# A change to a kernel

A Trainium2 kernel in raw Bass. Each change is traced through the code before it is run; then its result is given, and at the end why.

## The inputs

From the reference program:

~~~python
D_MODEL = 1024
BATCH = 1
SEQ = 256
DEPTH = 2
DEC_BATCH = 8
DEC_SEQ = 4
PAST_LEN = 1024
PAGE_SIZE = 128
N_AB = (DEPTH + 1) // 2
N_C = DEPTH // 2
MLA_HEADS = 8
Q_LORA = 384
KV_LORA = 256
NOPE_DIM = 64
ROPE_DIM = 32
QK_DIM = NOPE_DIM + ROPE_DIM
V_DIM = 64
ROPE_THETA = 10000.0
Q_BLOCK = 128
GLA_HEADS = 4
GLA_DK = 128
GLA_DV = 128
GLA_GATE_RANK = 16
GLA_TAU = 16.0
GLA_CHUNK = 64
S5_GROUP = 16
S5_GROUPS = D_MODEL // S5_GROUP
S5_STATE = 64
DT_MIN = 0.001
DT_MAX = 0.1
D_FF = 4 * D_MODEL
PLE_DIM = 256
EPS = 1e-6
IN_SPLITS = (Q_LORA, KV_LORA, ROPE_DIM, GLA_HEADS * GLA_DK, GLA_HEADS * GLA_DK,
             GLA_HEADS * GLA_DV, GLA_GATE_RANK, GLA_HEADS * GLA_DV)
IN_AB = sum(IN_SPLITS)
MIX_AB = MLA_HEADS * V_DIM + GLA_HEADS * GLA_DV
kernel_name = 'mla_gla_s5_hybrid_step'
~~~

The reference program's inputs, by name, type and shape:

~~~text
x_prompt: float32 [1, 256, 1024]
x_sample: float32 [8, 4, 1024]
cache_ckv: float32 [1, 80, 128, 256]
cache_kpe: float32 [1, 80, 128, 32]
state_gla: float32 [1, 8, 4, 128, 128]
state_s5_re: float32 [1, 8, 64, 64]
state_s5_im: float32 [1, 8, 64, 64]
page_table: int32 [8, 8]
p_prompt: float32 [2, 1, 256, 256]
p_sample: float32 [2, 8, 4, 256]
g_norm_ab: float32 [1, 1024]
w_in_ab: float32 [1, 1024, 2736]
g_qlat: float32 [1, 384]
w_uq: float32 [1, 384, 768]
g_kvlat: float32 [1, 256]
w_ukv: float32 [1, 256, 1024]
g_qh: float32 [1, 96]
g_kh: float32 [1, 96]
w_gla_a2: float32 [1, 16, 512]
b_gla_a: float32 [1, 512]
g_gla_o: float32 [1, 128]
w_out_ab: float32 [1, 1024, 1024]
g_norm_c: float32 [1, 1024]
s5_a_re: float32 [1, 64, 64]
s5_a_im: float32 [1, 64, 64]
s5_log_dt: float32 [1, 64]
s5_b_re: float32 [1, 64, 64, 16]
s5_b_im: float32 [1, 64, 64, 16]
s5_c_re: float32 [1, 64, 16, 64]
s5_c_im: float32 [1, 64, 16, 64]
s5_d: float32 [1, 1024]
w_glu: float32 [1, 1024, 2048]
g_norm_mlp: float32 [2, 1024]
w_up: float32 [2, 1024, 4096]
w_down: float32 [2, 4096, 1024]
g_norm_ple: float32 [2, 1024]
w_ple_gate: float32 [2, 1024, 1024]
w_ple_proj: float32 [2, 256, 1024]
~~~

## The kernel

This version passes the check below. Parts that the changes do not touch are left out, as marked.

~~~python
from contextlib import ExitStack
import numpy as np
import concourse.bass as bass
from concourse import mybir
F32 = mybir.dt.float32
F32R = mybir.dt.float32r
I32 = mybir.dt.int32
ALU = mybir.AluOpType
ACT = mybir.ActivationFunctionType
AX = mybir.AxisListType
P = 128
D, DB = 1024, 8
TP, NS, TS = 256, 8, 4
TN = NS * TS
T = TP + TN
H, NOPE, ROPE, VD = 8, 64, 32, 64
# ... lines 17 to 25 left out
FB = 32
SB = 32
J = TP // TS + NS
JP = TP // TS
EPS = 1e-6
SCALE = float(QK) ** -0.5
RING = 5
WUK = 32 + 256 + 32 + 256
# ... lines 34 to 48 stand in the diff
HI_ORDER = (1, 3, 2, 0)
def lay(sizes):
    at, out = 0, {}
    for name, n in sizes:
# ... lines 53 to 58 left out
PARAM, NPARAM = lay([("g_ab", 8), ("g_mlp0", 8), ("g_ple0", 8), ("g_mlp1", 8), ("g_ple1", 8),
                     ("g_qlat", 3), ("g_kvlat", 2), ("g_qh", 1), ("g_kh", 1), ("g_kpe", 1), ("g_o", 1),
                     ("s5_d", 32), ("g_s5", 32), ("a_re", 32), ("a_im", 32), ("log_dt", 32)])
AB, NAB = lay([("wuq", QB * H * QK), ("wuk", KB * WUK), ("wuv", KB * 512), ("cqn", QB * T), ("ckvn", KB * T),
# ... lines 63 to 65 left out
S5A, NS5 = lay([("Bre", SB * 128), ("Bim", SB * 128), ("Cre", SB * 5 * 32), ("Cim", SB * 5 * 32), ("room", 512), ("toep", SB * 128),
                ("a2", FB * T), ("coef", 20 * 32)])
NARENA = max(NAB, NS5)
class Groups:
    def __init__(self):
        self.of = {}
        self.order = {"main": 0, "side": 0}
        self.freed = [0] * 8
    def add(self, name, kind, readers=1, bank=None):
        n = self.order[kind]
        if bank is None:
            bank = n % 4 + (4 if kind == "side" else 0)
        self.of[name] = (kind, bank, n + 1, self.freed[bank], readers)
# ... lines 79 to 85 stand in the diff
    main = lambda name, r=1: g.add(name, "main", r)
    side(("ss", 0))
    for n in ("cq0", "cq1", "cq2"):
        main(n, 2)
# ... lines 90 to 180 left out
    for L in range(2):
        if L == 1:
# ... lines 183 to 192 left out
                    g.add(("y5", i), "side", 4, 4 + turn % 4)
                    turn += 1
            for n in range(8):
# ... lines 196 to 222 stand in the diff
def program(nc, ins, outs):
    g = plan()
    ctx = ExitStack()
    with ctx:
        sb = lambda name, n, dt=F32: ctx.enter_context(nc.sbuf_tensor(name, [P, n], dt))
        sem = lambda name: ctx.enter_context(nc.semaphore(name))
        shared = [(f"ring{i}", UNIT) for i in range(RING)] + [("nT", DB * T), ("pT", 2 * T), ("hT", DB * T), ("sq", 4 * T), ("arena", NARENA)]
        with ExitStack() as names:
            inside, used = ([("a2hi", FB * T)] + [(f"hi{i}", UNIT) for i in range(HI[3])] + [("nhi", DB * T), ("phi", 2 * T), ("up1_lo", DB * T)]), S5A["Bre"][0]
            assert used == 0
            used = sum(size for _, size in inside)
            inside += [("between", S5A["a2"][0] - used), ("a2lo", FB * T)]
            assert inside[-2][1] > 0
            split = {n: names.enter_context(nc.sbuf_tensor(f"{n}_split", [P, size], F32R)) for n, size in shared[:-1] + inside}
        with ExitStack() as names:
            inside = [("before", sum(size for _, size in shared[:-1]) + AB["temp"][0])] + [(f"in_hi{i}", UNIT) for i in range(HI[0])] + [("in_nhi", DB * T)]
            assert HI[0] * UNIT <= AB["temp"][1]
            for n, size in inside:
# ... lines 241 to 247 stand in the diff
            inside, used = [("glu_before", sum(size for _, size in shared[:-1]))], 0
            for n, size, at in (("glu_nhi", DB * T, 0), ("glu_hi0", UNIT, S5A["Bim"][0]), ("glu_hi1", UNIT, S5A["Cre"][0]), ("glu_hi2", UNIT, S5A["Cim"][0])):
                if at > used:
                    inside.append((f"{n}_gap", at - used))
                inside.append((n, size))
                used = at + size
            for n, size in inside:
                split[n] = names.enter_context(nc.sbuf_tensor(f"{n}_split", [P, size], F32R))
        with ExitStack() as names:
            inside, used = [("pages_before", sum(size for _, size in shared[:-1]))], 0
            for n in ("wuk", "pages"):
                at, size = AB[n]
                inside += [(f"{n}_gap", at - used), (f"{n}_lo", size)]
                used = at + size
            for n, size in inside:
                split[n] = names.enter_context(nc.sbuf_tensor(f"{n}_split", [P, size], F32R))
        whole = {n: sb(n, size) for n, size in shared}
        ring = [whole[f"ring{i}"] for i in range(RING)]
        nT, pT, hT, sq, arena = (whole[n] for n in ("nT", "pT", "hT", "sq", "arena"))
        rs = sb("rs", T)
# ... lines 268 to 275 left out
        def view(buf, offset, size, **shape):
            v = buf[:, offset:offset + size]
            if shape:
                keys = list(shape)
                v = v.rearrange("p (" + " ".join(keys) + ") -> p " + " ".join(keys), **{k: shape[k] for k in keys})
            return v
# ... lines 282 to 284 left out
        prm = lambda name, **s: view(par, *PARAM[name], **s)
        bc = lambda ap, shape: ap.broadcast_to(shape)
        by_step = lambda ap: ap.rearrange("p (i j) -> p j i", i=TS)
        h3 = view(hT, 0, DB * T, b=DB, t=T)
        n3 = view(nT, 0, DB * T, b=DB, t=T)
# ... lines 290 to 308 left out
        S = ab("S", k=NPG, b=NS, c=32)
# ... lines 310 to 340 left out
        at = kto
# ... lines 342 to 373 left out
        Cre, Cim = s5("Cre", s=SB, i=5, c=32), s5("Cim", s=SB, i=5, c=32)
        toep = s5("toep", s=SB, i=4, c=32)
        a2 = s5("a2", f=FB, t=T)
        to0, a20, b0 = S5A["toep"][0], S5A["a2"][0], S5A["Bre"][0]
        braw = [view(arena, to0 + 512 * i, 512, s=SB, c=16) for i in range(2)]
        craw = [view(arena, to0 + 1024 + 512 * i, 512, s=SB, c=16) for i in range(2)]
        cur = [view(arena, to0 + 2048 + 512 * i, 512, s=SB, c=16) for i in range(2)]
        t16 = [view(arena, to0 + 3072 + 512 * i, 512, s=SB, c=16) for i in range(2)]
        a2hi = view(split["a2hi"], 0, FB * T, f=FB, t=T)
        a2lo = view(split["a2lo"], 0, FB * T, f=FB, t=T)
# ... lines 384 to 389 left out
        up_nhi = view(split["up_nhi"], 0, DB * T, b=DB, t=T)
        def phase(v):
            if v < NIN:
                return 0, HI[0], "in_hi"
            if v < NIN + NUP:
                return NIN, HI[1], "up_hi"
# ... lines 396 to 403 stand in the diff
            return split[f"{name}{HI_ORDER[slot] if name == 'hi' else slot}"]
# ... lines 405 to 410 stand in the diff
        rcos, rsin, mag = (view(arena, to + SB * JP * i, SB * JP, s=SB, j=JP) for i in range(3))
        rt = [view(arena, to + SB * JP * 2 + 1024 * i, 1024) for i in range(2)]
        vs0 = to + 3 * SB * JP
        vs = view(arena, vs0, 512, r=2, s=SB, b=NS)
        fin0 = vs0 + 512
        fin = view(arena, fin0, 64, r=2, s=SB)
# ... lines 417 to 430 left out
        cf = lambda i: coef[:, 32 * i:32 * (i + 1)]
        def sems(names):
            return [sem(n) for n in names.split()]
        (const_in, params_in, w_in, lin_in, p_in0, p_in1, kpe_in, table_in, wukT_in, s5raw_in, x0_in, out_done) = sems("const_in params_in w_in lin_in p_in0 p_in1 kpe_in table_in wukT_in s5raw_in x0_in  out_done")
        main_ready, side_ready, sumsq_step, atto_half = sems("main_ready side_ready sumsq_step atto_half")
        dve_step, act_step = sems("dve_step act_step")
        (ones_set, gr_gate, ga_one, value_ones, qbd_zero, s5_zero, toep_zero, sq_ready, n_ready, cqn_ready, ckvn_ready, kpeg_ready, kpe_squared, kper_ready, qh_ready, kh_ready,
# ... lines 438 to 440 left out
         hi_ready, unit_split, n_hi, n_split, a_hi, a_split, p_hi, p_split, gate_ready, pool_step, rotation_ready, turned_back, d_ready, x_ready, samples_in, wfin_ready, x_again, glu_first, squares_added, a_squared, first_squares, first_half, q_hi, q_placed, wuk_hi_ready, wuk_split, page_hi, page_split, first_split) = sems(
# ... lines 442 to 463 left out
        def result(eng, name):
            kind, bank, n = g.of[name][:3]
            eng.wait_ge(main_ready if kind == "main" else side_ready, n)
            return PS[bank]
        def bank_of(name):
            return evacuated[g.of[name][1]]
        def copied(eng, name, n=None):
            _, bank, _, before, readers = g.of[name]
            eng.wait_ge(evacuated[bank], before + (readers if n is None else n))
        def unit_done(u):
            n = UNITS[u]
            last = {"cq01": "cq1", "cq2kv0": "ckv0", "kv1x": "kpe"}.get(n)
            if last is None:
                if n[:2] in ("gq", "gk", "gr"):
                    last = (n[:2], 2 * int(n[2]) + 1)
                elif n[:2] == "gv":
                    last = ("gv", int(n[2]), 2)
                elif n[:3] == "out":
# ... lines 482 to 487 stand in the diff
                    last = ("proj", int(n[4]), 7)
                elif n[:4] == "gate":
                    last = ("gate", int(n[4]), 2 * int(n[6:]) + 1)
                else:
                    last = ("glu_g", int(n[3:]))
            return g.of[last][2]
        def value_pages(eng, page, which, done):
            for n in which:
                eng.dma_start(value_page(n)[:, 0:256], ins["ckv"][bass.ds(page(n), 1)].rearrange("o p n -> (o p) n")).then_inc(done, 16)
# ... lines 497 to 503 left out
        def _(sp):
            half = DB * T // 2
            for i in range(2):
                sp.dma_start(hT[:, half * i:half * i + half], ins["x"][:, half * i:half * i + half]).then_inc(x_in[i], 16)
            sp.dma_start(par[:, :], ins["param"]).then_inc(params_in, 16)
            def weights(lo, hi):
                for u in range(lo, hi):
                    if U["out2"] <= u <= U["up0_0"]:
                        sp.wait_ge(main_ready, g.of["ol0"][2])
                    elif u >= RING:
                        sp.wait_ge(main_ready, unit_done(u - RING))
# ... lines 515 to 517 left out
            def page_pairs(lo, hi):
                for p in range(lo, hi):
                    if p >= 4:
                        sp.wait_ge(side_ready, g.of[("kb", p - 4)][2])
# ... lines 522 to 524 left out
            first = U["out2"]
# ... lines 526 to 547 left out
        def _(pool):
# ... lines 549 to 575 left out
            pool.wait_ge(main_ready, g.of[("k", H - 1)][2])
            pool.wait_ge(wuk_hi_ready, 2)
            for cols in (slice(32, 288), slice(320, WUK)):
                pool.tensor_tensor(wuk_lo[:, :, cols], wuk[:, :, cols], as_whole(wuk_hi[:, :, cols]), ALU.subtract).then_inc(wuk_split, 1)
# ... lines 580 to 582 left out
            pool.wait_ge(main_ready, g.of[("att", H - 1)][2])
# ... lines 584 to 603 left out
            pool.wait_ge(main_ready, g.of["ol0"][2])
# ... lines 605 to 609 left out
            for i, n in enumerate(("b_re", "b_im")):
                pool.dma_start(arena[:, to0 + 512 * i:to0 + 512 * i + 512], ins[n]).then_inc(s5raw_in, 16)
            for i, n in enumerate(("c_re", "c_im")):
                pool.dma_start(arena[:, to0 + 1024 + 512 * i:to0 + 1536 + 512 * i], ins[n]).then_inc(s5raw_in, 16)
# ... lines 614 to 625 stand in the diff
                ins.then_inc(pool_step, 1)
                pool.wait_ge(pool_step, step[0])
            tt = lambda o, x, y, op: link(pool.tensor_tensor(o, x, y, op))
# ... lines 629 to 659 left out
            pool.wait_ge(main_ready, g.of[("proj", 0, 7)][2])
# ... lines 661 to 667 left out
        def _(pe):
            def bank(name):
                _, b, _, before, _ = g.of[name]
# ... lines 671 to 675 left out
            def unit(name):
                u = U[name]
                pe.wait_ge(unit_in[u % RING], 16 * (u // RING + 1))
                return ring[u % RING]
# ... lines 680 to 697 left out
            def split_unit(name):
                u = U[name]
                v = SPLITS.index(u)
                pe.wait_ge(unit_split, v + 1)
                return hi_part(v), lo_parts[u % RING]
            def project_split(name, w, col, width, rhs, wait=None, blocks=DB, last=True, first=True):
                ps = bank(name) if first else PS[g.of[name][1]]
                which = range(blocks) if isinstance(blocks, int) else blocks
                wh, wl = (x[:, 0:which.stop * width].rearrange("p (k n) -> p k n", n=width) for x in w)
                for k in which:
                    if wait:
                        wait(k)
                    xh, xl = rhs(k)
                    pe.matmul(ps[:, 0:T], wh[:, k, col:col + P], xh, start=first and k == which[0], stop=False)
                    pe.matmul(ps[:, 0:T], wh[:, k, col:col + P], xl, start=False, stop=False)
                    mm = pe.matmul(ps[:, 0:T], wl[:, k, col:col + P], xh, start=False, stop=last and k == which[-1])
                if last:
                    ready(mm, name)
            nsplit = lambda k: (nhi[:, k], nlo[:, k])
            up1_split = lambda k: (nhi[:, k], up1_lo[:, k])
            up_split = lambda k: (up_nhi[:, k], up_lo[:, k])
# ... lines 719 to 721 left out
            def up_first_units(L, rhs, use):
                for last in range(2):
                    for u in range(2):
                        w = split_unit(f"up{L}_{u}")
                        for c in range(2):
                            project_split(("up", L, 2 * u + c), w, P * c, 256, rhs, split_wait(use) if u == c == 0 else None,
                                          blocks=range(7, 8) if last else range(7), first=last == 0, last=last == 1)
                    if not last:
                        sumsq_of_two(1 + 3 * L)
            def project(name, w, col, m, width, rhs, wait=None, base=0, off=0, blocks=DB, last=True, first=True):
                ps = bank(name) if first else PS[g.of[name][1]]
                which = range(blocks) if isinstance(blocks, int) else blocks
                wv = w[:, off:off + which.stop * width].rearrange("p (k n) -> p k n", n=width)
                for k in which:
                    if wait:
                        wait(k)
                    mm = pe.matmul(ps[base:base + m, 0:T], wv[:, k, col:col + m], rhs(k), start=first and k == which[0], stop=last and k == which[-1])
                if last:
                    ready(mm, name)
# ... lines 741 to 892 left out
            def page_products(out, p, j, k, cols, start, stop):
                hi, lo = pages_hi[:, p % 4, j, k], pages_lo[:, p % 4, j, k]
# ... lines 895 to 1088 left out
            def mlp(L):
                if L == 1:
                    up_first_units(1, up1_split, 3)
                    for u in range(2, 16):
                        w = split_unit(f"up{L}_{u}")
                        for c in range(2):
                            project_split(("up", L, 2 * u + c), w, P * c, 256, up1_split)
                    for i in range(8):
# ... lines 1097 to 1120 stand in the diff
                        for k in range(4):
                            blk = 4 * (first + k) + s
                            pe.matmul(banks[k][32 * k:32 * k + 32, P * s:P * s + P], bm[:, blk, 3], cm[:, blk, 0:4].rearrange("p i c -> p (i c)"),
                                      start=s == 0 and bm is Bre, stop=False, skip_group_check=True)
                if first == 0:
                    pe.wait_ge(d_ready, 2)
                for s in range(4):
                    for k in range(4):
                        mm = pe.matmul(banks[k][32 * k:32 * k + 32, P * s:P * s + 32], ident[0:32, 0:32], diag_d[0:32, 4 * (first + k) + s],
                                       start=False, stop=s == 3, skip_group_check=True)
                        if s == 3:
                            ready(mm, ("G", first + k))
# ... lines 1133 to 1138 left out
            def shifted(i):
                ps = bank(("u", i))
                b = 4 * (i // 4)
                pe.wait_ge(h_gated, b + 4)
                for t in range(TS):
                    mm = pe.matmul(ps[32 * t:32 * t + 32, 0:4 * J], ident[:, 32 * (i % 4):32 * (i % 4) + 32],
                                   h3[:, b:b + 4, J * t:J * t + J], start=True, stop=True, skip_group_check=True)
                ready(mm, ("u", i))
            def ple(L):
                if L == 1:
# ... lines 1149 to 1152 left out
                    project_split(("gate", L, 0), w, 0, 256, nsplit, split_wait(4), blocks=range(7), last=False)
                    sumsq_of_two(5)
                    project_split(("gate", L, 0), w, 0, 256, nsplit, split_wait(4), blocks=range(7, 8), first=False)
# ... lines 1156 to 1162 left out
                wp = unit(f"proj{L}")
                for i in range(8):
                    project(("proj", L, i), wp, P * i, P, D, lambda k: p3[:, k], blocks=2)
                    if i == 0:
                        sumsq_of_two(2)
# ... lines 1168 to 1186 stand in the diff
            sumsq_part(3, 7)
            b_turned(14)
            b_turned(15)
            for i in range(9, 12):
# ... lines 1191 to 1228 left out
            def glu_pieces(i, lo, hi, wait=None):
                w = hi_part(SPLITS.index(U[f"glu{i}"])), lo_parts[U[f"glu{i}"] % RING]
                for name, col in (("glu_a", 0), ("glu_g", P)):
                    project_split((name, i), w, col, 256, glu_split, wait, blocks=range(lo, hi), last=hi == DB, first=lo == 0)
# ... lines 1233 to 1242 left out
        def _(act):
# ... lines 1244 to 1249 left out
                for b in range(DB):
                    square(k, b)
            def h_final(k, b):
# ... lines 1253 to 1259 stand in the diff
                h_final(k, b)
                slot = b % 4
                if k in LATE and b >= 4:
                    act.wait_ge(squares_added, 3 * LATE.index(k) + b // 2 - 1)
                    slot = 2 + b % 2
                elif b >= 4:
                    act.wait_ge(sumsq_step, b - 3)
                act.activation(sq3[:, slot], h3[:, b], ACT.Square).then_inc(sq_ready, 1)
            def gained_hi(k, b, gain, to=nhi):
                h_final(k, b)
                act.activation(to[:, b], h3[:, b], ACT.Copy, scale=gain[:, b:b + 1]).then_inc(n_hi, 1)
            def rsqrt(out, name, rows=P, scale=1.0, width=T):
                ps = result(act, name)
                link(act.activation(out, ps[0:rows, 0:width], ACT.Ln, scale=scale, bias=eps[0:rows, :]))
                act.activation(out, out, ACT.Exp, scale=-0.5).then_inc(bank_of(name), 1)
            def table_with_exp_and_ln():
                act.add_instruction(mybir.InstLoadActFuncSet(name=nc.get_next_instruction_name(), act_func_set_id=6, engine=mybir.EngineType.Activation))
            parts = [0]
            def hi_unit(u):
# ... lines 1279 to 1289 stand in the diff
            table_with_exp_and_ln()
            act.wait_ge(ones_set, 5)
            for b in range(DB):
                h_final(0, b)
                act.activation(n3[:, b], h3[:, b], ACT.Square).then_inc(sq_ready, 1)
            hi_unit(0)
            rsqrt(rs[:, :], ("ss", 0))
            act.wait_ge(unit_in[1], 16)
            for b in range(DB):
                act.wait_ge(n_ready, b + 1)
                act.activation(in_nhi[:, b], n3[:, b], ACT.Copy).then_inc(n_hi, 1)
# ... lines 1301 to 1305 left out
            for i, n in enumerate(("cq0", "cq1", "cq2", "ckv0", "ckv1")):
                in_ahead(("cq01", "cq01", "cq2kv0", "cq2kv0", "kv1x")[i])
                ps = result(act, n)
                act.activation(sqlat[:, i], ps[:, 0:T], ACT.Square).then_inc(bank_of(n), 1)
# ... lines 1310 to 1322 left out
            for i in range(GH):
                in_ahead("gv1")
                if i == 0:
                    act.wait_ge(kpe_in, 16 * NS * NPG)
                    act.activation(kpesq.rearrange("p g k -> p (g k)"), ab("kpe"), ACT.Square).then_inc(ckpe_squared, 1)
# ... lines 1328 to 1442 left out
            for h in range(GH):
                ps = result(act, ("go", h))
                act.activation(dT[:, h], ps[:, 0:T], ACT.Square).then_inc(bank_of(("go", h)), 1)
# ... lines 1446 to 1456 left out
            squared_keys(24, 30)
            weights(0)
            squared_keys(30, NP)
# ... lines 1460 to 1469 stand in the diff
                    if before:
                        before(i)
                    e = (tA, tB)[n % 2]
# ... lines 1473 to 1498 left out
            act.activation(cf(0), prm("log_dt"), ACT.Exp).then_inc(s5_exp, 1)
            hi_unit(U["up0_0"])
            for b in range(DB):
                gained_hi(1, b, prm("g_mlp0"), up_nhi)
                square(1, b)
                if b == 3:
                    hi_unit(U["up0_1"])
                if b == 5:
                    hi_unit(U["up0_2"])
            act.wait_ge(s5_angle, 1)
            act.activation(cf(4), cf(1), ACT.Exp).then_inc(s5_sin, 1)
            act.activation(cf(5), cf(2), ACT.Sin).then_inc(s5_sin, 1)
# ... lines 1511 to 1532 stand in the diff
                    for half in range(2):
# ... lines 1534 to 1541 stand in the diff
                lo = 32 * (i % 4)
# ... lines 1543 to 1560 stand in the diff
                act.activation(Bre[:, 2 * n:2 * n + 4].rearrange("p s i c -> p (s i c)"), ps[:, :], ACT.Copy).then_inc(bank_of(("BT", n)), 1)
            normed_gates(0, [("gate", 0, i) for i in range(8)], before=turned_b_and_square)
            turned_b_and_square(8)
            turned_re(12)
            rsqrt(rsi, ("ss", 3), width=J)
# ... lines 1566 to 1583 left out
            def n_hi_half(half):
                for i in range(4):
                    copied(act, ("y5", 4 * half + i))
                for b in range(4 * half, 4 * half + 4):
                    act.activation(glu_nhi[:, b], n3[:, b], ACT.Copy).then_inc(n_hi, 1)
# ... lines 1589 to 1634 left out
        def _(dve):
# ... lines 1636 to 1649 left out
            def lo_unit(u):
                while parts[0] < len(SPLITS) and SPLITS[parts[0]] <= u:
                    v = parts[0]
                    parts[0] += 1
                    dve.wait_ge(hi_ready, v + 1)
                    slot = SPLITS[v] % RING
                    V.tensor_tensor(lo_parts[slot][:, :], ring[slot][:, :], as_whole(hi_part(v)[:, :]), ALU.subtract).then_inc(unit_split, 1)
# ... lines 1657 to 1662 left out
            def add_squares(k, part):
                at = 3 * LATE.index(k)
                dve.wait_ge(sq_ready, 8 * k + 4 + 2 * part)
                if part:
                    dve.wait_ge(squares_added, at + part)
                V.tensor_tensor(sq[:, 0:2 * T], sq[:, 0:2 * T], sq[:, 2 * T:4 * T], ALU.add).then_inc(squares_added, 1)
            def lo_half(v, half):
# ... lines 1670 to 1672 left out
                lo = V.tensor_tensor(lo_parts[v][:, at:at + UNIT // 2], ring[v][:, at:at + UNIT // 2], as_whole(hi_part(v)[:, at:at + UNIT // 2]), ALU.subtract)
# ... lines 1674 to 1795 left out
            def key_sums(lo, hi):
                ss = ssq.rearrange("p (k b) h -> p k b h", b=NS)
# ... lines 1798 to 1892 left out
            def key_squares(c):
# ... lines 1894 to 1896 left out
                ss = ssq.rearrange("p (k b) h -> p k b h", b=NS)
# ... lines 1898 to 1937 left out
            def less_maxima(c):
                ps = result(dve, f"mB{c}")
                Sc = four(S, c).rearrange("p k b c -> p k (b c)")
                V.tensor_tensor(Sc, Sc, bc(ps[:, 0:P].unsqueeze(1), [P, NPG, P]), ALU.subtract).then_inc(bank_of(f"mB{c}"), 1)
                new = ab("snew")[0:TN, P * c:P * c + P]
                V.tensor_tensor(new, new, ps[0:TN, 0:P], ALU.subtract).then_inc(bank_of(f"mB{c}"), 1)
# ... lines 1944 to 1966 left out
            for k in range(4):
                V.tensor_copy(by_step(mix[:, k])[:, JP:J], ps[:, TN * k:TN * k + TN].rearrange("p (j i) -> p j i", i=TS)).then_inc(bank_of("oa"), 1)
            def add_to_h(names, at=0):
# ... lines 1970 to 1980 stand in the diff
                    V.scalar_tensor_tensor(a2[:, i], ps[:, 0:T], 0.0, rs[:, :], ALU.max, ALU.mult).then_inc(bank_of(("up", 1, i)), 1)
                    lo_unit(U["up1_0"] + i // 2 + 3)
                if i:
                    dve.wait_ge(a_hi, i)
                    V.tensor_tensor(a2lo[:, i - 1], a2[:, i - 1], as_whole(a2hi[:, i - 1]), ALU.subtract).then_inc(a_split, 1)
            def gated(base, values, gates, after=None, normed=False):
                for i in range(8):
                    e = (tA, tB)[(base + i) % 2]
                    if normed:
                        ps = result(dve, gates[i])
                        V.tensor_tensor(e, ps[:, 0:T], rs[:, :], ALU.mult).then_inc(bank_of(gates[i]), 1)
# ... lines 1992 to 1995 left out
                    V.tensor_tensor(h3[:, i], h3[:, i], e, ALU.add).then_inc(h_gated, 1)
# ... lines 1997 to 2013 left out
            def s5_prepare():
# ... lines 2015 to 2028 left out
                V.tensor_scalar(cf(2), cf(2), 3.1415925, -3.1415925, ALU.min, ALU.max).then_inc(s5_angle, 1)
# ... lines 2030 to 2032 left out
                lr, li, l2r, l2i, l4r, l4i = (cf(i) for i in range(7, 13))
# ... lines 2034 to 2049 left out
                tt(t1, li, aim, ALU.mult)
                tt(cf(15), t0, t1, ALU.add)
                tt(cf(15), cf(15), cf(13), ALU.mult)
                tt(t0, li, are, ALU.mult)
                tt(t1, cf(14), aim, ALU.mult)
# ... lines 2055 to 2115 stand in the diff
                        turned_im(n)
            gated(0, [("proj", 0, i) for i in range(8)], [("gate", 0, i) for i in range(8)], after=turned_b, normed=True)
            turned_im(13)
# ... lines 2119 to 2134 left out
            def turned_sums(i):
# ... lines 2136 to 2138 left out
                V.tensor_tensor(z[:, 1], z[:, 1], zt[:, 0], ALU.subtract).then_inc(x_start, 1)
# ... lines 2140 to 2229 left out
def constants():
    c = np.zeros((P, NCONST), np.float32)
    def put(name, rows, a):
        at, n = CONST[name]
# ... lines 2234 to 2238 left out
    same = (q[:, None] // TS == q[None, :] // TS) & (q[:, None] <= q[None, :])
# ... lines 2240 to 2243 left out
    half = ROPE // 2
# ... lines 2245 to 2263 left out
def arrays(a):
    a = {k: np.asarray(v) for k, v in a.items()}
    f = np.float32
    def blocks(w):
        k, n = w.shape
        return w.reshape(k // P, P, n).transpose(1, 0, 2).reshape(P, -1)
    def cols(v):
        return v.reshape(-1, P).T
    def units(w, width):
        return [blocks(w[:, i:i + width]) for i in range(0, w.shape[1], width)]
    win = a["w_in_ab"][0]
    at = np.cumsum([0, 384, 256, 32, 512, 512, 512, 16, 512])
    cq, ckv, kpe, gq, gk, gv, ga, gr = (win[:, at[i]:at[i + 1]] for i in range(8))
    third = blocks(np.concatenate([ckv[:, P:], kpe, ga, np.zeros((D, 2 * P - P - 48), f)], 1))
    stream = [blocks(cq[:, 0:256]), blocks(np.concatenate([cq[:, 256:], ckv[:, :P]], 1)),
              third]
    for w in (gq, gk, gv, gr):
# ... lines 2281 to 2290 stand in the diff
    glu = a["w_glu"][0]
    for i in range(8):
        stream.append(blocks(np.concatenate([glu[:, P * i:P * i + P], glu[:, D + P * i:D + P * i + P]], 1)))
    stream += layer(1)
    par = np.zeros((P, NPARAM), f)
    def put(name, v, rows=slice(None)):
# ... lines 2297 to 2344 left out
    data = arrays(inputs)
# ... lines 2346 to 2360 left out
~~~

## The check

Each version is built for the chip and then run in the instruction-level simulator with its race detector on. The run must end, and the outputs must be finite and agree with the reference within bounds. A version can fail by a data race, a semaphore race, a deadlock, NaN or inf, wrong values, a read of memory that it has not written, or a refusal by the build. The simulator fills memory that was never written with NaN and refuses most reads of bytes that still belong to an earlier tile.

## Change 1, to the kernel above

~~~diff
--- before.py
+++ after.py
@@ -34,15 +34,19 @@
 AHEAD = 2
 UNIT = 2048
 NEG = -1e30
+CHUNKS = (("up", 0), ("up", 1), ("down", 0), ("up", 2), ("down", 1), ("up", 3), ("down", 2), ("down", 3))
+BLOCKS0 = [(kind, c, i) for kind, c in CHUNKS for i in range(8)]
 UNITS = (["cq01", "cq2kv0", "kv1x"] + ["gq0", "gq1", "gk0", "gk1", "gv0", "gv1", "gr0", "gr1"]
          + [f"out{i}" for i in range(4)]
-         + [f"up0_{i}" for i in range(16)] + [f"down0_{i}" for i in range(16)] + ["proj0"] + [f"gate0_{i}" for i in range(4)]
+         + [f"{kind}0_{4 * c + m}" for kind, c in CHUNKS for m in range(4)] + ["proj0"] + [f"gate0_{i}" for i in range(4)]
          + [f"glu{i}" for i in range(8)]
          + [f"up1_{i}" for i in range(16)] + [f"down1_{i}" for i in range(16)] + ["proj1"] + [f"gate1_{i}" for i in range(4)])
 U = {n: i for i, n in enumerate(UNITS)}
-SPLITS = [i for i in range(len(UNITS)) if i <= U["gr1"] or U["up0_0"] <= i <= U["up0_15"] or i >= U["glu0"]]
+SPLITS = [i for i in range(len(UNITS)) if i <= U["gr1"] or U["up0_0"] <= i <= U["down0_15"] or i >= U["glu0"]]
 NIN = U["gr1"] + 1
-NUP = 16
+HALF = 8 * T
+assert UNITS[U["up0_0"]:U["proj0"]][-8:] == [f"down0_{i}" for i in range(8, 16)]
+NUP = 32
 NGLU = 8
 HI = (3, 3, 3, 4)
 LATE = (1, 2, 4, 5)
@@ -79,7 +83,11 @@
         self.order[kind] += 1
         self.freed[bank] += readers
 def turns(i):
-    return range(3 * i - 3, 3 * i) if 1 <= i <= 4 else range(0)
+    return range(3 * i - 12, 3 * i - 9) if 4 <= i <= 7 else range(0)
+def name0(kind, c, i):
+    return ("up", 0, 8 * c + i) if kind == "up" else ("down", 0, i, c)
+def down_done(L, i):
+    return ("down", 0, i, 3) if L == 0 else ("down", 1, i)
 def plan():
     g = Groups()
     side = lambda name, r=1: g.add(name, "side", r)
@@ -196,27 +204,28 @@
                 main(("glu_a", n))
                 main(("glu_g", n))
         side(("ss", 1 + 3 * L))
-        for i in range(FB):
-            main(("up", L, i))
-        for i in range(8):
-            main(("down", L, i))
         if L == 0:
-            for i in range(3):
-                g.add(("G", i), "side", 4, 4 + i)
-            main(("G", 3), 4)
+            for kind, c, i in BLOCKS0:
+                main(name0(kind, c, i))
+        else:
+            for i in range(FB):
+                main(("up", L, i))
+            for i in range(8):
+                main(("down", L, i))
         g.add(("ss", 2 + 3 * L), "side", 1, 7)
         for i in range(8):
             main(("proj", L, i))
             main(("gate", L, i), 1)
             if L == 0:
-                if i == 0:
-                    for k in range(4, 8):
-                        g.add(("G", k), "side", 4, k)
+                if 1 <= i <= 2:
+                    for k in range(3):
+                        g.add(("G", 4 * i - 4 + k), "side", 4, 4 + k)
+                    main(("G", 4 * i - 1), 4)
                 for n in turns(i):
                     g.add(("BT", n), "side", 1, 4 + n % 3)
-                if 5 <= i:
-                    g.add(("u", i - 5), "side", 1, i - 1)
         if L == 0:
+            for i in range(3):
+                g.add(("u", i), "side", 1, 4 + i)
             for n in range(12, 16):
                 main(("BT", n))
     return g
@@ -241,7 +250,10 @@
                 split[n] = names.enter_context(nc.sbuf_tensor(f"{n}_split", [P, size], F32R))
         with ExitStack() as names:
             inside = [("to_c", sum(size for _, size in shared[:-1]) + S5A["Cre"][0])] + [(f"up_hi{i}", UNIT) for i in range(HI[1])] + [("up_nhi", DB * T), ("up_lo", DB * T)]
-            assert HI[1] * UNIT + 2 * DB * T <= S5A["toep"][0] - S5A["Cre"][0]
+            used = S5A["Cre"][0] + HI[1] * UNIT + 2 * DB * T
+            assert used <= S5A["toep"][0]
+            inside += [("to_a2", S5A["a2"][0] - used)] + [(f"a2{part}{half}", HALF) for half in range(2) for part in ("hi", "lo")]
+            assert 4 * HALF == FB * T and UNIT <= HALF
             for n, size in inside:
                 split[n] = names.enter_context(nc.sbuf_tensor(f"{n}_split", [P, size], F32R))
         with ExitStack() as names:
@@ -396,8 +408,19 @@
             if v < NIN + NUP + NGLU:
                 return NIN + NUP, HI[2], "glu_hi"
             return NIN + NUP + NGLU, HI[3], "hi"
+        def last_down(v):
+            return v - NIN - NUP + 4 if 0 <= v - NIN - NUP + 4 < 4 else None
+        def hi_before(v):
+            first, slots, _ = phase(v)
+            n = last_down(v)
+            if n is not None:
+                return (None, v - 2, v - 3, v - 2)[n]
+            before = v - slots - (SPLITS[v] > U["proj1"])
+            return before if before >= first else None
         def hi_part(v):
             first, slots, name = phase(v)
+            if last_down(v) is not None:
+                return split[("nT", "a2hi0", "a2lo0", "a2hi0")[last_down(v)]][:, 0:UNIT]
             if SPLITS[v] == U["proj1"]:
                 return split["up1_lo"][:, 0:UNIT]
             slot = (v - first - (SPLITS[v] > U["proj1"])) % slots
@@ -405,6 +428,9 @@
         nhi = view(split["nhi"], 0, DB * T, b=DB, t=T)
         glu_nhi = view(split["glu_nhi"], 0, DB * T, b=DB, t=T)
         phi = view(split["phi"], 0, 2 * T, b=2, t=T)
+        half_hi = [view(split[f"a2hi{half}"], 0, HALF, f=8, t=T) for half in range(2)]
+        half_lo = [view(split[f"a2lo{half}"], 0, HALF, f=8, t=T) for half in range(2)]
+        half_raw = [view(arena, a20 + (2 * half + 1) * HALF, HALF, f=8, t=T) for half in range(2)]
         as_whole = lambda ap: ap.bitcast(F32)
         ustk = view(arena, a20, SB * J, s=SB, j=J)
         to = a20 + SB * J
@@ -482,6 +508,8 @@
                     last = ("out", 2 * int(n[3:]) + 1)
                 elif n[:2] == "up":
                     last = ("up", int(n[2]), 2 * int(n[4:]) + 1)
+                elif n[:5] == "down0":
+                    last = ("down", 0, 2 * (int(n[6:]) % 4) + 1, int(n[6:]) // 4)
                 elif n[:4] == "down":
                     last = ("down", int(n[4]), int(n[6:]) // 2)
                 elif n[:4] == "proj":
@@ -614,12 +642,15 @@
             pool.dma_start(arena[:, a20 + FB * T - 512:a20 + FB * T], ins["g_rows"]).then_inc(s5raw_in, 16)
             c0 = S5A["Cre"][0]
             pool.memset(arena[:, b0:c0], 0.0).then_inc(s5_zero, 1)
-            pool.wait_ge(main_ready, g.of[("up", 0, FB - 1)][2])
-            pool.memset(arena[:, c0:to0], 0.0).then_inc(s5_zero, 1)
+            pool.wait_ge(main_ready, g.of[("down", 0, 7, 2)][2])
+            rows = view(arena, c0, 2 * SB * 5 * 32, n=2 * SB * 5, c=32)
+            for half in range(2):
+                pool.memset(rows[64 * half:64 * half + 64, :, 16 - 16 * half:32 - 16 * half], 0.0).then_inc(s5_zero, 1)
+            pool.wait_ge(s5_zero, 3)
             pool.wait_ge(c_copied, 20)
             pool.memset(arena[:, to0:to0 + SB * 128], 0.0).then_inc(toep_zero, 1)
             for i in range(8):
-                pool.wait_ge(main_ready, g.of[("down", 0, i)][2])
+                pool.wait_ge(main_ready, g.of[("down", 0, i, 3)][2])
             step = [0]
             def link(ins):
                 step[0] += 1
@@ -1097,24 +1128,22 @@
                         for half in range(2):
                             w = split_unit(f"down{L}_{2 * i + half}")
                             project_split(("down", L, i), w, 0, P, lambda k: (a2hi[:, 16 * half + k], a2lo[:, 16 * half + k]),
-                                          (lambda k: pe.wait_ge(a_split, 16 * half + k + 1)) if i == 0 else None,
+                                          (lambda k: pe.wait_ge(a_split, FB + 16 * half + k + 1)) if i == 0 else None,
                                           blocks=16, first=half == 0, last=half == 1)
                     return
                 up_first_units(0, up_split, 1)
-                for u in range(2, 16):
-                    w = split_unit(f"up{L}_{u}")
-                    for c in range(2):
-                        project_split(("up", L, 2 * u + c), w, P * c, 256, up_split)
-                for i in range(8):
-                    for half in range(2):
-                        w = unit(f"down{L}_{2 * i + half}")
-                        if i == 0:
-                            pe.wait_ge(a_squared, 16 * half + 16)
-                        project(("down", L, i), w, 0, P, P, lambda k: a2[:, 16 * half + k], blocks=16, first=half == 0, last=half == 1)
-                lag_products(0)
+                for kind, c, i in BLOCKS0[4:]:
+                    if i % 2 == 0:
+                        w = split_unit(f"{kind}0_{4 * c + i // 2}")
+                    if kind == "up":
+                        project_split(name0(kind, c, i), w, P * (i % 2), 256, up_split)
+                    else:
+                        project_split(name0(kind, c, i), w, P * (i % 2), 256, lambda k: (half_hi[c % 2][:, k], half_lo[c % 2][:, k]),
+                                      (lambda k: pe.wait_ge(a_split, 8 * c + k + 1)) if i == 0 else None)
             def lag_products(first):
                 pe.wait_ge(b_copied, 16)
                 pe.wait_ge(c_copied, 20)
+                pe.wait_ge(s5_zero, 3)
                 banks = [bank(("G", first + k)) for k in range(4)]
                 for s in range(4):
                     for bm, cm in ((Bre, Cre), (Bim, Cim)):
@@ -1168,19 +1197,19 @@
                     if i % 2 == 0:
                         w = unit(f"gate{L}_{i // 2}")
                     project(("gate", L, i), w, P * (i % 2), P, 256, nk, norm_wait(2 + 3 * L) if i == 0 else None)
-                    if i == 0:
-                        lag_products(4)
+                    if 1 <= i <= 2:
+                        lag_products(4 * i - 4)
                     for n in turns(i):
                         b_turned(n)
                     if i:
                         sumsq_part(3, i - 1)
-                    if i >= 5:
-                        shifted(i - 5)
             mlp(0)
             ple(0)
             def keep_busy(ps, times):
                 for _ in range(times):
                     pe.matmul(ps, ident, h3[:, 0], start=True, stop=True, skip_group_check=True)
+            for i in range(3):
+                shifted(i)
             b_turned(12)
             keep_busy(bank(("BT", 13))[:, 0:T], 3)
             b_turned(13)
@@ -1253,7 +1282,7 @@
                 if k == 0:
                     act.wait_ge(x_in[b // 4], 16)
                 elif k in (1, 2, 5):
-                    copied(act, ("out", b) if k == 1 else ("down", k // 3, b))
+                    copied(act, ("out", b) if k == 1 else down_done(k // 3, b))
                 else:
                     act.wait_ge(h_gated, 8 * (k - 3) + b + 1)
             def square(k, b):
@@ -1279,11 +1308,10 @@
                 while parts[0] < len(SPLITS) and SPLITS[parts[0]] <= u:
                     v = parts[0]
                     parts[0] += 1
-                    first, slots, _ = phase(v)
-                    slots += SPLITS[v] > U["proj1"]
                     act.wait_ge(unit_in[SPLITS[v] % RING], 16 * (SPLITS[v] // RING + 1))
-                    if v - slots >= first:
-                        act.wait_ge(main_ready, unit_done(SPLITS[v - slots]))
+                    before = hi_before(v)
+                    if before is not None:
+                        act.wait_ge(main_ready, unit_done(SPLITS[before]))
                     act.activation(hi_part(v)[:, :], ring[SPLITS[v] % RING][:, :], ACT.Copy).then_inc(hi_ready, 1)
             def in_ahead(name):
                 hi_unit(min(U[name] + 2, NIN - 1))
@@ -1460,10 +1488,17 @@
             key_factors(1)
             weights(1)
             def squared_up(L, i):
-                if L == 0:
-                    hi_unit(min(U["up0_0"] + (i + 1) // 2 + 2, U["up0_15"]))
                 copied(act, ("up", L, i))
                 act.activation(a2[:, i], a2[:, i], ACT.Square).then_inc(a_squared, 1)
+            def mlp0(lo, hi):
+                for n in range(lo, hi):
+                    kind, c, i = BLOCKS0[n]
+                    hi_unit(min(U["up0_0"] + (n + 1) // 2 + 2, U["down0_15"]))
+                    if kind == "up":
+                        raw = half_raw[c % 2][:, i]
+                        copied(act, ("up", 0, 8 * c + i))
+                        act.activation(half_hi[c % 2][:, i], raw, ACT.Square)
+                        act.activation(raw, raw, ACT.Square).then_inc(a_squared, 1)
             def normed_gates(base, names, before=None, after=None):
                 for i in range(8):
                     n = base + i
@@ -1511,22 +1546,20 @@
             act.activation(cf(6), cf(2), ACT.Sin, scale=0.5).then_inc(s5_sin, 1)
             table_with_exp_and_ln()
             rsqrt(rs[:, :], ("ss", 1))
-            for i in range(6):
-                squared_up(0, i)
+            mlp0(0, 6)
             act.wait_ge(s5_zero, 1)
             for e in range(4):
                 src = (cur, braw)[e % 2]
-                squared_up(0, 6 + 3 * e)
+                mlp0(6 + 3 * e, 7 + 3 * e)
                 act.wait_ge(b_power, e + 1)
                 for r, dst in enumerate((Bre, Bim)):
                     for half in range(2):
                         lo = 64 * half
                         act.activation(dst[lo:lo + 64, :, 3 - e, 16 * half:16 * half + 16], src[r][lo:lo + 64], ACT.Copy).then_inc(b_copied, 1)
-                    squared_up(0, 7 + 3 * e + r)
-            for i in range(18, FB):
-                squared_up(0, i)
-            act.wait_ge(s5_zero, 2)
-            for e in range(5):
+                    mlp0(7 + 3 * e + r, 8 + 3 * e + r)
+            mlp0(18, 56)
+            act.wait_ge(main_ready, g.of[("down", 0, 7, 2)][2])
+            def c_copies(e):
                 act.wait_ge(c_power, e + 1)
                 src = craw if e == 0 else (cur, braw)[e % 2]
                 for r, dst in enumerate((Cre, Cim)):
@@ -1534,8 +1567,12 @@
                         lo = 64 * half
                         act.activation(dst[lo:lo + 64, :, e, 16 * half:16 * half + 16], src[r][lo:lo + 64], ACT.Copy,
                                        scale=1.0 if r == 0 else -1.0).then_inc(c_copied, 1)
+            c_copies(0)
+            c_copies(1)
+            mlp0(56, len(BLOCKS0))
+            c_copies(2)
             squares(2)
-            act.wait_ge(toep_zero, 1)
+            c_copies(3)
             def lag_matrices(i):
                 ps = result(act, ("G", i))
                 copied(act, ("G", i), 1)
@@ -1543,18 +1580,18 @@
                 for k in (1, 2, 3):
                     act.activation(toep[32 * k:32 * k + 32, 4 * i:4 * i + 4, k:4], ps[lo:lo + 32, :].rearrange("p (s i c) -> p s i c", s=4, i=4)[:, :, 0:4 - k],
                                    ACT.Copy).then_inc(bank_of(("G", i)), 1)
-            for i in range(4):
-                lag_matrices(i)
-                if i == 1:
-                    rsqrt(rs[:, :], ("ss", 2))
+            rsqrt(rs[:, :], ("ss", 2))
+            c_copies(4)
             def turned_b_and_square(i):
                 if i:
                     for n in turns(i - 1):
                         if n % 2 == 0:
                             turned_re(n)
                     square(3, i - 1)
-                if i == 1:
-                    for k in range(4, 8):
+                if i == 2:
+                    act.wait_ge(toep_zero, 1)
+                if 2 <= i <= 3:
+                    for k in range(4 * i - 8, 4 * i - 4):
                         lag_matrices(k)
             def turned_re(n):
                 ps = result(act, ("BT", n))
@@ -1970,11 +2007,30 @@
                 for i, n in enumerate(names, at):
                     ps = result(dve, n)
                     V.tensor_tensor(h3[:, i], h3[:, i], ps[:, 0:T], ALU.add).then_inc(bank_of(n), 1)
-            def up(L, which):
-                for i in which:
-                    ps = result(dve, ("up", L, i))
-                    V.scalar_tensor_tensor(a2[:, i], ps[:, 0:T], 0.0, rs[:, :], ALU.max, ALU.mult).then_inc(bank_of(("up", L, i)), 1)
-                    lo_unit(min(U["up0_0"] + i // 2 + 2, U["up0_15"]))
+            lows = [0]
+            def low_squares(n):
+                while lows[0] < n:
+                    c, i = lows[0] // 8, lows[0] % 8
+                    lows[0] += 1
+                    dve.wait_ge(a_squared, lows[0])
+                    V.tensor_tensor(half_lo[c % 2][:, i], half_raw[c % 2][:, i], as_whole(half_hi[c % 2][:, i]), ALU.subtract).then_inc(a_split, 1)
+            def mlp0(lo, hi):
+                for n in range(lo, hi):
+                    kind, c, i = BLOCKS0[n]
+                    name = name0(kind, c, i)
+                    ps = result(dve, name)
+                    if kind == "up":
+                        V.scalar_tensor_tensor(half_raw[c % 2][:, i], ps[:, 0:T], 0.0, rs[:, :], ALU.max, ALU.mult).then_inc(bank_of(name), 1)
+                    else:
+                        V.tensor_tensor(h3[:, i], h3[:, i], ps[:, 0:T], ALU.add).then_inc(bank_of(name), 1)
+                    lo_unit(min(U["up0_0"] + n // 2 + 2, U["down0_15"]))
+                    low_squares(8 * c + i if kind == "up" else 8 * c + 16 if c < 2 else FB)
+                    if kind == "down" and c == 3 and i % 2:
+                        for j in (i - 1, i):
+                            copied(dve, name0(kind, c, j))
+                            V.tensor_scalar(n3[:, j], h3[:, j], prm("g_ple0")[:, j:j + 1], None, ALU.mult).then_inc(n_ready, 1)
+                        if i in (5, 7):
+                            add_squares(2, i // 2 - 2)
             def up_split(i):
                 if i < FB:
                     ps = result(dve, ("up", 1, i))
@@ -2055,61 +2111,58 @@
                 tt(t0, t0, t1, ALU.subtract)
                 tt(cf(14), t0, cf(13), ALU.mult)
                 copied(dve, ("ss", 1))
-                up(0, range(0, 3))
-                def cmul(out, x, cr, ci, done, between=()):
+                mlp0(0, 3)
+                def cmul(out, x, cr, ci, done, between=(0, 0)):
                     cr, ci = (bc(c.unsqueeze(2), [P, SB, 16]) for c in (cr, ci))
                     tt(t16[0], x[0], cr, ALU.mult)
                     tt(t16[1], x[1], ci, ALU.mult)
                     tt(out[0], t16[0], t16[1], ALU.subtract)
-                    up(0, between)
+                    mlp0(*between)
                     tt(t16[0], x[0], ci, ALU.mult)
                     tt(t16[1], x[1], cr, ALU.mult)
                     V.tensor_tensor(out[1], t16[0], t16[1], ALU.add).then_inc(done, 1)
                 dve.wait_ge(s5raw_in, 80)
                 tt(braw[0], braw[0], g_rows, ALU.mult)
                 tt(braw[1], braw[1], g_rows, ALU.mult)
-                up(0, range(3, 5))
-                cmul(cur, braw, cf(15), cf(14), b_power, range(5, 6))
+                mlp0(3, 5)
+                cmul(cur, braw, cf(15), cf(14), b_power, (5, 6))
                 for e in range(1, 4):
-                    up(0, range(3 + 3 * e, 5 + 3 * e))
+                    mlp0(3 + 3 * e, 5 + 3 * e)
                     dve.wait_ge(b_power, e)
                     if e >= 2:
                         dve.wait_ge(b_copied, 4 * (e - 1))
-                    cmul((cur, braw)[e % 2], (cur, braw)[1 - e % 2], lr, li, b_power, range(5 + 3 * e, 6 + 3 * e))
-                up(0, range(15, FB))
+                    cmul((cur, braw)[e % 2], (cur, braw)[1 - e % 2], lr, li, b_power, (5 + 3 * e, 6 + 3 * e))
+                mlp0(15, 40)
                 V.tensor_copy(t0[:, 0:1], cf(0)[:, 0:1]).then_inc(c_power, 1)
                 dve.wait_ge(b_copied, 16)
                 for e in range(1, 5):
+                    if e == 3:
+                        mlp0(50, len(BLOCKS0))
+                        add_squares(2, 2)
                     dve.wait_ge(c_power, e)
                     if e >= 3:
                         dve.wait_ge(c_copied, 4 * (e - 1))
-                    cmul((cur, braw)[e % 2], craw if e == 1 else (cur, braw)[1 - e % 2], lr, li, c_power)
+                    cmul((cur, braw)[e % 2], craw if e == 1 else (cur, braw)[1 - e % 2], lr, li, c_power, (35 + 5 * e, 36 + 5 * e) if e < 3 else (0, 0))
+                    if e < 3:
+                        mlp0(36 + 5 * e, 40 + 5 * e)
             s5_prepare()
-            for i in range(8):
-                add_to_h([("down", 0, i)], i)
-                copied(dve, ("down", 0, i))
-                V.tensor_scalar(n3[:, i], h3[:, i], prm("g_ple0")[:, i:i + 1], None, ALU.mult).then_inc(n_ready, 1)
-                if i in (4, 6):
-                    add_squares(2, i // 2 - 2)
             V.tensor_tensor(cf(13), prm("s5_d"), prm("g_s5"), ALU.mult).then_inc(d_ready, 1)
             dve.wait_ge(d_ready, 1)
             V.tensor_tensor(diag_d[0:32], bc(cst("ident")[0:32, 0:32].unsqueeze(1), [32, SB, 32]), bc(cf(13)[0:32].unsqueeze(2), [32, SB, 32]),
                             ALU.mult).then_inc(d_ready, 1)
-            add_squares(2, 2)
-            dve.wait_ge(toep_zero, 1)
             def lag_diagonals(i):
                 ps = result(dve, ("G", i))
                 lo = 32 * (i % 4)
                 V.tensor_copy(toep[0:32, 4 * i:4 * i + 4], ps[lo:lo + 32, :].rearrange("p (s i c) -> p s i c", s=4, i=4)).then_inc(bank_of(("G", i)), 1)
-            for i in range(4):
-                lag_diagonals(i)
             copied(dve, ("ss", 2))
             def turned_im(n):
                 ps = result(dve, ("BT", n))
                 V.tensor_copy(Bim[:, 2 * n - 2:2 * n + 2].rearrange("p s i c -> p (s i c)"), ps[:, :]).then_inc(bank_of(("BT", n)), 1)
             def turned_b(i):
-                if i == 0:
-                    for k in range(4, 8):
+                if i == 1:
+                    dve.wait_ge(toep_zero, 1)
+                if 1 <= i <= 2:
+                    for k in range(4 * i - 4, 4 * i):
                         lag_diagonals(k)
                 for n in turns(i):
                     if n % 2:
@@ -2281,10 +2334,15 @@
         stream += units(w, 256)
     stream += units(a["w_out_ab"][0], 256)
     def layer(i):
-        out = units(a["w_up"][i], 256)
-        for n in range(8):
-            w = blocks(a["w_down"][i][:, P * n:P * n + P])
-            out += [w[:, :UNIT], w[:, UNIT:]]
+        out = []
+        if i == 0:
+            for kind, c in CHUNKS:
+                out += units(a["w_up"][0][:, D * c:D * c + D] if kind == "up" else a["w_down"][0][D * c:D * c + D], 256)
+        else:
+            out += units(a["w_up"][i], 256)
+            for n in range(8):
+                w = blocks(a["w_down"][i][:, P * n:P * n + P])
+                out += [w[:, :UNIT], w[:, UNIT:]]
         out += [blocks(a["w_ple_proj"][i])] + units(a["w_ple_gate"][i], 256)
         return out
     stream += layer(0)
~~~

### Trace

1. Hunks in order.
- Constants: `CHUNKS`, `BLOCKS0`; unit order interleaved; `SPLITS` covers the down0 units; `NUP` = 32, `HALF` = 8*288 = 2304.
- `turns`, `name0`, `down_done`; `plan()`: main groups in `BLOCKS0` order, G groups moved to i = 1 and 2, u groups moved after the loop.
- Arena aliases `a2hi0/a2lo0/a2hi1/a2lo1`; `hi_before`, `hi_part`; `half_*` views; `unit_done`.
- Pool: C memset striped, `s5_zero` now reaches 3.
- PE: MLP 0 order, `a_split` offset by FB in layer 1, lag products moved.
- ACT and DVE: `mlp0`, C copies spread out, lag matrices moved.
- `arrays`: down weights of layer 0 cut by row chunk.

2. Space. Arena offsets: Bre 0, Bim 4096, Cre 8192, Cim 13312, room 18432, toep 18944, a2 23040, end of a2 32256. `used` = 8192 + 6144 + 4608 = 18944, so the assert against `S5A["toep"][0]` holds exactly. The gap is 4096, then a2hi0 23040, a2lo0 25344, a2hi1 27648, a2lo1 29952 to 32256. `half_raw` at `a20 + (2 * half + 1) * HALF` is 25344 and 29952, the lo areas. They agree.

3. Weights and names. Down chunk c takes rows `D * c:D * c + D`, width 256: four units of 8*256 = 2048. PE asks for `{kind}0_{4 * c + i // 2}`. Block n=16 is ("down",0,0,0) on down0_0; n=63 is ("down",0,7,3) on down0_15. `up_first_units` covers n=0..3 and the loop starts at `BLOCKS0[4:]`. `unit_done` for down0_11 gives ("down",0,7,2), n=55. Correct.

4. Do the last four hi parts overwrite live bytes? down0_12 goes to nT with no wait; printed layer-0 MLP code reads `up_nhi`, `up_lo`, not nT, until DVE writes `n3` at n=57, after `result` of both n=56 and n=57, the only users of down0_12. Earlier uses of nT lie partly in omitted lines; the printed ring wait puts this write many PE groups later. down0_13 goes to a2hi0 after v-2 = down0_11, the last reader of chunk 2. down0_14 goes to a2lo0 after v-3, also down0_11. down0_15 waits down0_13. All protected.

5. Half buffers. n=24 writes `half_raw[0][:, 0]` after main_ready of that group, which PE finishes after down chunk 0 (n=16..23). Matmuls complete in program order by the Trainium skill (TensorE page), so chunk-0 reads are over. n=40 does the same for half 1 after n=32..39. `g_rows` sits at 31744..32256, inside raw blocks 6 and 7 of half 1; these are first written at n=14, and the reads precede `mlp0(3, 5)` with a `b_power` wait between. Closed.

6. Squares: ACT writes `half_hi` with no increment, then squares `raw` in place with `.then_inc(a_squared, 1)`. Can DVE read hi too early? ACT's queue is strict FIFO, and the second instruction, issued behind the first and of equal length, completes later. The in-place write follows the earlier read by the same engine. How strictly the detector takes this is not printed; it remains a small risk.

7. `low_squares` counts. At n=15 lows 15; n=16 gives 16; n=32 gives 24; n=48 gives 32. PE needs 8 at n=16, 16 at n=32, 24 at n=48, 32 at n=56. All are available. Layer 1 then needs FB + 16*half + k + 1, matching the 32 new increments.

8. Cycle during B powers? DVE n=13 needs a_squared 13, ACT block 12, which ACT does before waiting `b_power` 3. DVE n=14 in e=3 needs ACT block 13, after b_power 3, already given. n=15 needs block 14; n=16 needs block 15, done before the wait for b_power 4. No cycle.

9. Cycle at the tail? ACT at n=53 wants hi of unit 29 and waits PE n=55. DVE at n=54 waits that hi. PE 54 and 55 need banks freed by n=50 and 51 and unit 27, whose lo came at n=50. They run. ACT at n=57 wants unit 31 and waits n=59; DVE n=58 waits for it; PE 59 needs bank of n=55 and unit 29, both done. No cycle.

10. Squares of k=2. DVE n=61 waits sq_ready 20. ACT reaches `squares(2)` after c_copies(0..2), needing c_power 3, given before n=46. ACT b=4 waits squares_added 4, from part 0; b=6 waits 5, from part 1 at n=63, which waits sq_ready 22. Part 2 waits 24. It resolves. DVE e=3 waits c_copied 8, e=4 waits 12 from c_copies(2), already done; c_copies(3), (4) follow c_power 4, 5.

11. C area. ACT now waits main_ready n=55 rather than s5_zero 2. Up_hi slots are last read by down0_11; the hi parts of down0_12 to down0_15 are elsewhere. Pool zeroes partitions 0..63, columns 16..31, and partitions 64..127, columns 0..15; ACT writes the complements, e = 0..4. The bytes are disjoint, though interleaved. The view has 320*32 = 10240 elements, exactly Cre and Cim; the 512 of room are no longer zeroed, and no printed line needs those zeros. PE waits `s5_zero` 3 and `c_copied` 20. Pool's start partitions 0 and 64 are the halves ACT uses.

12. Lag products. At i=1 PE runs G0..3 on banks 4..6 and one main bank; the plan adds three side and one main in that order after gate 1. DVE `turned_b(1)` waits toep_zero, which needs c_copied 20, finished before ACT's gate loop. ACT at i=2 does `square(3,1)` then matrices 0..3, each behind one DVE copy. PE at i=2 needs G0..2 evacuated: given there. G7's main bank is gate 1's, freed; proj 3 reuses G3's, freed by ACT at i=2. G4..7 finish at i=2, before BT0 at i=4 lets B be overwritten.

13. turns(4..7) = 0..11, twelve groups. u0..u2 on banks 4..6 follow BT9, 10, 11; BT10 is freed by ACT in `turned_b_and_square(8)`, before anything there waits on BT12. Plan and PE order both put u before BT12. The evacuation of u is in omitted lines.

14. h3 accumulation. The write to h3[0] at n=16 and the read at n=32 are separated by the bank chain: PE n=20 waits evacuation, DVE waits n=20. The last write is followed by `copied(dve, name0(kind, c, j))`. `n_ready` still gets eight increments.

15. Pool's rotation tables overlay a2 from 25344, after waits on all ("down",0,i,3). Safe.

16. Weighing. No fault follows from the printed lines. The riskiest new access is the hi part of down0_13 over a2hi0, closed by `return (None, v - 2, v - 3, v - 2)[n]` with `unit_done`. Remaining doubt: the unincremented `half_hi` write, the interleaved memset, and omitted lines. The forecast is a pass.

Verdict before the run: it passes the check (chance of passing: 77 in 100).

### Result

The version passed the check. It also gave the right result on a Trainium2 chip.

## Why change 1 passed

A near version failed with a data race:

~~~text
RaceCondition: Serialization hazard (Pool instruction with Q7 core 0 writing SBUF partitions 64-79 then Pool instruction with Q7 core 4 writing SBUF partitions 64-79): the earlier instruction is Pool instruction #157 and engine Pool is only synchronized with Pool instructions through #155 when the current instruction issues; two Q7 cores both reading, or both writing, the same 16 SBUF partitions at the same time can corrupt data and hang the Pool engine (seen on trn2 hardware). Make the Pool engine wait for the earlier instruction's completion before it issues the current one.
Earlier instruction:
[cut]
~~~

From that version to this one:

~~~diff
--- before.py
+++ after.py
@@ -647,4 +647,5 @@
             for half in range(2):
                 pool.memset(rows[64 * half:64 * half + 64, :, 16 - 16 * half:32 - 16 * half], 0.0).then_inc(s5_zero, 1)
+            pool.wait_ge(s5_zero, 3)
             pool.wait_ge(c_copied, 20)
             pool.memset(arena[:, to0:to0 + SB * 128], 0.0).then_inc(toep_zero, 1)
~~~

The easiest place to break is Pool's sequence of memsets. The change splits the C clear in two: `rows[64 * half:64 * half + 64, ...]`. The second piece starts at partition 64, and cores are counted from the operand's start, so core 0 writes partitions 64-79. The following `toep` memset spans all 128 partitions, so there core 4 writes 64-79. The bytes are disjoint, but the rule stated by the message concerns two cores on the same 16 partitions.

Without the added line, only `pool.wait_ge(c_copied, 20)` stands between them. ACT's C copies wait for `("down", 0, 7, 2)` and `c_power`, not for the C clears, so 20 copies say nothing about those clears being complete. The near version's message reports exactly this pattern: core 0, then core 4, on 64-79. Its instruction #157 is likely the second C memset.

`pool.wait_ge(s5_zero, 3)` counts one B clear and two C clears, so both pieces are complete. The earlier B clear also spans 128 partitions; it is ordered before the pieces because ACT waits `s5_zero` 1 before later blocks, on which `("down", 0, 7, 2)` depends. In the kernel before the change both clears started at partition 0, so each core kept its own partitions. The given chip result of this version was right; no chip result is given for the near version.

The trace in hindsight. The forecast was right. The deciding reason is missing, though: step 11 came nearest, noting "start partitions 0 and 64", disjoint bytes and PE's wait for `s5_zero` 3. It never asked which Q7 core serves partitions 64-79 in consecutive memsets, nor named Pool's own wait. Step 16 kept "the interleaved memset" only as a doubt and ranked the hi part of down0_13 as riskiest. The pass settles for the checker the doubt about the unincremented `half_hi` write in step 6. Steps 4 and 13 leaned partly on left-out lines.

To carry over. When a Pool compute instruction is split so that a piece starts at a nonzero partition, map its Q7 cores from that start and require a completion wait, direct or through other engines, or an explicit drain, before a neighbouring Pool instruction in which another core serves the same 16 partitions and both read, or both write, them, even if the bytes are disjoint.
